# A change to a kernel

A Trainium2 kernel in raw Bass. Each change is traced through the code before it is run; then its result is given, and at the end why.

## The inputs

From the reference program:

~~~python
D_MODEL = 1024
BATCH = 1
SEQ = 512
DEPTH = 1
N_META = 16
ATT_HEADS = 8
ATT_HEAD_DIM = D_MODEL // 16
ATT_WIDTH = ATT_HEADS * ATT_HEAD_DIM
KV_LATENT = D_MODEL // 8
IDX_HEADS = 4
IDX_DIM = D_MODEL // 16
TOPK_MAX = 256
Q_BLOCK = 128
ML_HEADS = 4
ML_V_DIM = D_MODEL // 8
ML_QK_DIM = ML_V_DIM // 2
ML_WIDTH = ML_HEADS * ML_V_DIM
ML_CHUNK = 64
CONV_WIDTH = 4
GATE_SOFTCAP = 15.0
M_INIT = -1e30
D_FF = ((8 * D_MODEL // 3 + 255) // 256) * 256
LN_EPS = 1e-5
IN_SIZES = (ATT_WIDTH, KV_LATENT, IDX_HEADS * IDX_DIM, IDX_DIM, IDX_HEADS,
            2 * ML_HEADS * ML_QK_DIM, ML_WIDTH, ML_WIDTH, ML_HEADS, ML_HEADS)
D_IN = sum(IN_SIZES)
kernel_name = "hymba_dsa_mlstm_macaron_deepnorm"
_drawn_inputs = setup_inputs
def setup_inputs(seed: int = 0) -> dict:
    key = jax.random.key(seed)
    ks = jax.random.split(key, 24)
    beta = (8 * DEPTH) ** -0.25
    f32 = jnp.float32
    def nrm(k, shape, scale):
        return jax.random.normal(k, shape, f32) * scale
    return {
        "x": nrm(ks[0], (BATCH, SEQ, D_MODEL), 1.0),
        "meta_tokens": nrm(ks[1], (N_META, D_MODEL), 1.0),
        "ln1_g": 1.0 + nrm(ks[2], (DEPTH, D_MODEL), 0.02),
        "ln1_b": nrm(ks[3], (DEPTH, D_MODEL), 0.02),
        "ffn1_w_gate": nrm(ks[4], (DEPTH, D_MODEL, D_FF), D_MODEL ** -0.5),
        "ffn1_w_up": nrm(ks[5], (DEPTH, D_MODEL, D_FF), D_MODEL ** -0.5),
        "ffn1_w_down": nrm(ks[6], (DEPTH, D_FF, D_MODEL), D_FF ** -0.5 * beta),
        "w_in": nrm(ks[7], (DEPTH, D_MODEL, D_IN), D_MODEL ** -0.5),
        "w_uk": nrm(ks[8], (DEPTH, ATT_HEADS, ATT_HEAD_DIM, KV_LATENT), ATT_HEAD_DIM ** -0.5),
        "w_uv": nrm(ks[9], (DEPTH, ATT_HEADS, KV_LATENT, ATT_HEAD_DIM), KV_LATENT ** -0.5),
        "kv_norm_g": 1.0 + nrm(ks[10], (DEPTH, KV_LATENT), 0.02),
        "conv_w": nrm(ks[11], (DEPTH, CONV_WIDTH, 2 * ML_HEADS * ML_QK_DIM), CONV_WIDTH ** -0.5),
        "b_igate": nrm(ks[12], (DEPTH, ML_HEADS), 0.1),
        "b_fgate": jnp.linspace(3.0, 6.0, ML_HEADS, dtype=f32)[None, :] + nrm(ks[13], (DEPTH, ML_HEADS), 0.1),
        "ml_norm_g": 1.0 + nrm(ks[14], (DEPTH, ML_WIDTH), 0.02),
        "w_out": nrm(ks[15], (DEPTH, D_MODEL, D_MODEL), D_MODEL ** -0.5 * beta),
        "ln2_g": 1.0 + nrm(ks[16], (DEPTH, D_MODEL), 0.02),
        "ln2_b": nrm(ks[17], (DEPTH, D_MODEL), 0.02),
        "ffn2_w_gate": nrm(ks[18], (DEPTH, D_MODEL, D_FF), D_MODEL ** -0.5),
        "ffn2_w_up": nrm(ks[19], (DEPTH, D_MODEL, D_FF), D_MODEL ** -0.5),
        "ffn2_w_down": nrm(ks[20], (DEPTH, D_FF, D_MODEL), D_FF ** -0.5 * beta),
        "ln3_g": 1.0 + nrm(ks[21], (DEPTH, D_MODEL), 0.02),
        "ln3_b": nrm(ks[22], (DEPTH, D_MODEL), 0.02),
    }
def setup_inputs(seed=0):
    import zlib
    import numpy as np
    out = dict(_drawn_inputs(seed))
    spreads = {}
    factors = {'kv_norm_g': 8.0,
     'b_igate': 64.0,
     'ml_norm_g': 44.838,
     'ln2_g': 2.832,
     'ln2_b': 2.835,
     'ln3_g': 7.568,
     'ln3_b': 7.78}
    for name, (base, spread) in spreads.items():
        noise = np.random.default_rng([zlib.crc32(name.encode()), seed]).standard_normal(out[name].shape)
        drawn = base * np.exp(spread * noise) if base else spread * noise
        out[name] = __import__('jax').numpy.asarray(drawn.astype(out[name].dtype))
    for name, factor in factors.items():
        out[name] = (out[name] * factor).astype(out[name].dtype)
    return out
~~~

## The kernel

This version passes the check below. Parts that the changes do not touch are left out, as marked.

~~~python
from contextlib import ExitStack
import numpy as np
import concourse.bass as bass
from concourse import mybir
F32 = mybir.dt.float32
F32R = mybir.dt.float32r
ALU = mybir.AluOpType
ACT = mybir.ActivationFunctionType
AX = mybir.AxisListType
P = 128
D = 1024
KT = D // P
N_META = 16
SEQ = 512
T = N_META + SEQ
HT = T // 2
D_FF = 2816
FT = D_FF // P
ATT_H, ATT_D, LAT = 8, 64, 128
IDX_H = 4
TOPK = min(256, SEQ // 4)
ML_H, ML_DV = 4, 128
CONV = 4
SOFTCAP = 15.0
EPS = 1e-5
ALPHA = 2.0 ** 0.25
IDX_SCALE = IDX_H ** -0.5 * 64 ** -0.5
ATT_SCALE = ATT_D ** -0.5
K_SCALE = 64 ** -0.5
START = [0] + [N_META + P * j for j in range(4)]
ROWS = [N_META] + [P] * 4
NT = len(START)
END = [s + r for s, r in zip(START, ROWS)]
C_QA, C_CKV, C_QI, C_KI, C_WI = 0, 512, 640, 896, 960
C_QK, C_V, C_O, C_IF = 964, 1476, 1988, 2500
S_KI, S_WI, S_IF = 128, 192, 248
UW = 2048
HALF_W = UW // 2
HALF_FT = FT // 2
HALF_SEQ = SEQ // 2
DOWN_W = HALF_FT * P
FFN_UNITS = FT + 2 * KT
MIX_UNITS = 14
UNIT0 = {0: 0, 2: FFN_UNITS + MIX_UNITS}
MIX0 = FFN_UNITS
# ... lines 46 to 51 stand in the diff
V_MLG, V_CONV = 32, 36
NV = V_CONV + CONV * 4
WARM_START, WARM_NORM = 10, 32
MASKED, TAKEN, UNPICKED = -2.0e38, -3.0e38, -1.0e30
ABSENT = 3.2e38
DROPS = END[1] - TOPK
def build(nc, a, out):
    ctx = ExitStack()
    with ctx:
        def sb(name, shape, dt=F32, scope=ctx):
            return scope.enter_context(nc.sbuf_tensor(name, shape, dt))
        def sem(name):
            return ctx.enter_context(nc.semaphore(name))
        ps = ctx.enter_context(nc.psum_tensor("ps", [P, 8, 512], F32))
        def pair(b):
            return ps[:, b:b + 2, 0:HT]
        x = sb("x", [P, KT, T])
        wraw = sb("wraw", [P, 2, UW])
        whi = sb("whi", [P, 2, UW], F32R)
        wlo = sb("wlo", [P, 2, UW], F32R)
        sil = sb("sil", [P, 2, T])
        ht = sb("ht", [P, 2, T])
        ident = sb("ident", [P, P])
        mean_w = sb("mean_w", [P, P])
        vec = sb("vec", [P, NV])
        vrows = sb("vrows", [NV, P])
        zsum, ssum = ht[:, 0, :], ht[:, 1, :]
        def cols(v, p):
            return halves(v) if p == 0 else v[:, N_META:T]
        def flat(v, p):
            return v if p == 0 else v[:, N_META:T]
        def bank(b, p):
            return pair(b) if p == 0 else ps[:, b, :]
        def moving(v, p):
            if p == 0:
                return [(e, HT, v[:, e * HT:(e + 1) * HT]) for e in range(2)]
            return [(0, SEQ, v[:, N_META:T])]
        def halves(v):
            return v.rearrange("p (b n) -> p b n", b=2)
        split_scope = ExitStack()
        xh = sb("xh", [P, KT, T], F32R, split_scope)
        xl = sb("xl", [P, KT, T], F32R, split_scope)
        with ExitStack() as s:
            xin = sb("xin", [P, NT, D], F32, s)
        with ExitStack() as s:
            hh = sb("hh", [P, FT, T], F32R, s)
            hl = sb("hl", [P, FT, T], F32R, s)
        with ExitStack() as s:
            qi = sb("qi", [P, 4, T], F32, s)
            qa = sb("qa", [P, 4, T], F32, s)
            ql = sb("ql", [P, ATT_H, T], F32, s)
            ct = sb("ct", [P, T], F32, s)
            cs = sb("cs", [P, NT, 256], F32, s)
            wuk = sb("wuk", [P, 4, LAT], F32, s)
            wuv = sb("wuv", [P, ATT_H, ATT_D], F32, s)
            qk = sb("qk", [P, 4, T], F32, s)
            upad = sb("upad", [P, 4 * (T + CONV - 1)], F32, s)
            v1 = sb("v1", [P, NT, ML_H, VW], F32, s)
            sg = sb("sg", [P, 4, T], F32, s)
            sc = sb("sc", [P, sum(END[1:])], F32, s)
            rows = sb("rows", [P, 2, T], F32, s)
            kvg = sb("kvg", [P, LAT], F32, s)
            bg = sb("bg", [P, 8], F32, s)
            wi = sb("wi", [P, NT, IDX_H], F32, s)
            gate = sb("gate", [P, NT, 8], F32, s)
            gate2 = sb("gate2", [P, NT, 4], F32, s)
            tok = sb("tok", [P, NT, 12], F32, s)
            top8 = sb("top8", [P, 2, 8], F32, s)
            keep8 = sb("keep8", [P, 2, 8], F32, s)
            crms = sb("crms", [P, 2, NT], F32, s)
            smax = sb("smax", [P, NT, ATT_H], F32, s)
            nmax = sb("nmax", [P, NT, ATT_H], F32, s)
            rsum = sb("rsum", [P, NT, ATT_H], F32, s)
            rinv = sb("rinv", [P, NT, ATT_H], F32, s)
            bst = sb("bst", [P, ML_H * 4, 6], F32, s)
            mv = sb("mv", [P, ML_H * 4, 2], F32, s)
            mls = sb("mls", [P, 3, ML_H * 4], F32, s)
        split_scope.close()
        with ExitStack() as s:
            zrow = sb("zrow", [P, 4, D], F32, s)
            gb = sb("gb", [P, 2, D], F32, s)
        bst3 = sil[:, 0, 0:4 * KT * 6].rearrange("p (j n) -> p j n", j=4)
        mv3 = sil[:, 0, 192:200].rearrange("p (j n) -> p j n", j=4)
        sd3, rstd3 = sil[:, 0, 200:204], sil[:, 0, 204:208]
        SC_OFF = [None] + [sum(END[1:j]) for j in range(1, NT)]
        kit = qi[:, 2, :]
# ... lines 138 to 144 stand in the diff
        qs = wt_flat[:, 6 * P + 2 * SEQ:6 * P + 4 * SEQ].rearrange("p (c q) -> p c q", c=2)
        st = wt_flat[:, 6 * P + 4 * SEQ:6 * P + 4 * SEQ + 8 * VW].rearrange("p (j c v) -> p j c v", j=4, c=2)
        qi_flat = qi[:, :, :].rearrange("p c t -> p (c t)")
        wts = qi_flat[:, 0:4 * SEQ].rearrange("p (j g q) -> p j g q", j=4, g=ML_H)
        place = (0, 2, 1, 3)
        kw = sil[:, :, :].rearrange("p e t -> p (e t)")[:, 0:1024].rearrange("p (i f) -> p i f", i=4)
        e_arg, k_arg = sil[0:4, 0, :], sil[0:4, 1, :]
        up = upad[:, :].rearrange("p (c t) -> p c t", c=4)
        nums = upad[:, 0:ML_H * 4 * VW].rearrange("p (h j v) -> p h j v", h=ML_H, j=4)
        pbuf = [qi[:, :, :], upad[:, 0:4 * T].rearrange("p (h t) -> p h t", h=4)]
        pt_flat = v1[:, :, :, :].rearrange("p j h v -> p (j h v)")
        qk_flat = qk[:, :, :].rearrange("p c t -> p (c t)")
        olt = [qk_flat[:, g * 512:(g + 1) * 512] for g in range(2)]
        yatt = qk_flat[:, 1024:1536]
        ig_row, lf_row = ht[0:4, 0, :], ht[0:4, 1, :]
        def yml(h):
            return (ht if h < 2 else rows)[:, h % 2, N_META:T]
        b_row, m_row = rows[0:4, 0, :], rows[0:4, 1, :]
        cmat = cs[:, :, 0:LAT]
        x_split = sem("x_split")
        const_ready = sem("const_ready")
        rows_in = [sem(f"rows_in{c}") for c in range(2)]
        vrows_in = sem("vrows_in")
        x_turned = sem("x_turned")
        vec_turned = sem("vec_turned")
        vec_ready = sem("vec_ready")
        x_copied = sem("x_copied")
        xin_hi = sem("xin_hi")
        raw_in = [sem("raw_in0"), sem("raw_in1")]
        gate0_in = sem("gate0_in")
        gate0_hi = sem("gate0_hi")
        gate0_lo = sem("gate0_lo")
        w_hi = sem("w_hi")
        w_lo = sem("w_lo")
        w_used = sem("w_used")
        F = []
        for p in range(3):
            names = ["gate_done", "silu_done", "mul_done", "hh_done", "hl_done"] if p != 1 else []
            names += ["z_done"]
            if p != 2:
                names += ["sq_done", "sums_done", "zsum_done", "stats_done", "mu2_done", "var_done", "varc_done",
                          "sd_done", "rstd_done", "sub_done", "norm_done", "hi_done", "aff_done", "split_done"]
            F.append({n: sem(f"{n}{p}") for n in names})
        half_done = sem("half_done")
        proj_evac = sem("proj_evac")
# ... lines 190 to 238 left out
        yml_lo = sem("yml_lo")
        ql_done = sem("ql_done")
        ql_ready = sem("ql_ready")
        s_done = sem("s_done")
        s_masked = sem("s_masked")
        nmax_ready = sem("nmax_ready")
        p_ready = sem("p_ready")
# ... lines 246 to 248 left out
        pv_step = sem("pv_step")
        ol_ready = sem("ol_ready")
        y_done = sem("y_done")
        y_ready = sem("y_ready")
        yt_turned = sem("yt_turned")
        ya_hi = sem("ya_hi")
        ya_lo = sem("ya_lo")
# ... lines 256 to 267 left out
        def landed(u, s, late):
            return 16 * u + (32 - 16 * s + (16 if late and s else 0))
# ... lines 270 to 283 left out
        def _(sp):
            w_in = kview(a["w_in"])
            w_out = kview(a["w_out"])
            def load_inputs(c):
                w = slice(c * (D // 2), (c + 1) * (D // 2))
                sp.dma_start(xin[0:N_META, 0, w], a["meta_tokens"][:, w]).then_inc(rows_in[c], 16)
                sp.dma_start(xin[:, 1:NT, w], a["x"][0].rearrange("(j p) d -> p j d", p=P)[:, :, w]).then_inc(rows_in[c], 16)
# ... lines 291 to 332 left out
            def mixer():
                for n in range(MIX_UNITS):
# ... lines 335 to 345 left out
                    if n < N_PROJ:
# ... lines 347 to 349 left out
                    else:
                        src = w_out[:, :, (n - N_PROJ) * 256:(n - N_PROJ + 1) * 256]
# ... lines 352 to 376 left out
        def _(pool):
# ... lines 378 to 391 left out
            def sums(p):
# ... lines 393 to 395 left out
                else:
                    pool.wait_ge(nm_spread, ML_H)
                    pool.wait_ge(tok_turned, 1)
                    pool.wait_ge(yml_lo, ML_H)
# ... lines 400 to 426 left out
            def mixer():
# ... lines 428 to 447 left out
                for j in range(1, NT):
# ... lines 449 to 474 left out
                mix_lo(N_PROJ)
                causal_mask(NT - 1)
                for h in range(ML_H):
                    pool.wait_ge(yml_hi, h + 1)
                    pool.tensor_tensor(xl[:, 4 + h, N_META:T], yml(h), xh[:, 4 + h, N_META:T].bitcast(F32),
                                       ALU.subtract)\
                        .then_inc(yml_lo, 1)
                mix_lo(N_PROJ + 1)
# ... lines 483 to 490 left out
        def _(act):
# ... lines 492 to 496 left out
            def hi(u, s, width, late, first=False):
                act.wait_ge(raw_in[s], landed(u, s, late))
# ... lines 499 to 513 left out
            def ffn(p):
                s, u0, late = F[p], UNIT0[p], p > 0
# ... lines 516 to 523 left out
                hi(u0 + 2, 0, UW, late)
                hidden(1, 1, True)
                with act.Fori(1, FT // 2 - 1) as i:
                    for e in range(2):
                        hi(2 * i + (u0 + 1 + e), 1 - e, UW, late)
                        hidden(2 * i + e, e, False)
                hi(u0 + FT - 1, 1, UW, late)
                hidden(FT - 2, 0, False)
                hi(u0 + FT, 0, DOWN_W, late)
                hidden(FT - 1, 1, False)
                hi(u0 + FT + 1, 1, DOWN_W, late)
                hi(u0 + FT + 2, 0, DOWN_W, late)
                with act.Fori(0, KT // 2 - 1) as i:
                    for e in range(2):
# ... lines 538 to 540 left out
                        hi(2 * m + (u0 + FT + 3), 1, DOWN_W, late)
                        hi(2 * m + (u0 + FT + 4), 0, DOWN_W, late)
# ... lines 543 to 546 left out
                hi(u0 + FT + 15, 1, DOWN_W, late)
                if p == 0:
                    hi(MIX0, 0, UW, late)
# ... lines 550 to 585 left out
            def mixer():
# ... lines 587 to 603 left out
                for k in range(4 * (NT - 1)):
# ... lines 605 to 642 left out
                def decays(h):
                    act.wait_ge(nm_spread, h + 1)
                    for j in range(1, NT):
# ... lines 646 to 653 left out
                                       ACT.Copy).then_inc(num_copied, 1)
                qk_out(4)
                act.wait_ge(tok_turned, 1)
                tt = ps[:, 6, 0:NT * 12].rearrange("p (j e) -> p j e", e=12)
                act.activation(tok[:, :, 0:4], tt[:, :, 0:4], ACT.Copy, scale=-1.0).then_inc(tok_ready, 1)
                act.activation(tok[:, :, 4:12], tt[:, :, 4:12], ACT.Exp).then_inc(tok_ready, 1)
                act.wait_ge(tok_ready, 2)
                for c, b in ((0, 4), (1, 7)):
                    act.wait_ge(esp_spread, c + 1)
                    act.activation(esp[:, c, :], ps[:, b, :], ACT.Exp).then_inc(esp_ready, 1)
                qk_out(5)
                decays(0)
                for c in range(4):
                    silu_qk(c)
                decays(1)
                v_out(6, 0)
                v_out(6, 1)
                decays(2)
                decays(3)
                v_out(7, 0)
                v_out(7, 1)
                o_out(16)
                o_out(17)
                hi(MIX0 + 10, 0, UW, True)
                copy_num(1)
                copy_num(2)
                o_out(18)
                copy_num(3)
                copy_num(4)
                o_out(19)
                mlstm_sd()
                for h in range(ATT_H):
                    act.wait_ge(ql_done, h + 1)
                    act.activation(ql[:, h, N_META:T], ps[:, 4 + h % 4, :], ACT.Copy).then_inc(ql_ready, 1)
                attention()
                for m in range(KT):
                    square(1, m, m % 2)
                    if m in LATE_UNITS:
                        hi(MIX0 + LATE_UNITS[m], LATE_UNITS[m] % 2, UW, True)
                hi(UNIT0[2] + 1, 1, UW, True)
            def mlstm_sd():
                act.wait_ge(ml_var, 1)
                act.activation(mls[:, 0, :], mls[:, 0, :], ACT.Sqrt).then_inc(ml_sd, 1)
            def mlstm_hi(h):
                act.wait_ge(yml_ready, h + 1)
# ... lines 699 to 705 stand in the diff
                        h = 4 * g + q
                        act.wait_ge(nmax_ready, k + 1)
                        if q == 0 and G >= 2:
                            act.wait_ge(pt_turned, TP0[G - 1])
                        if q == 0 and G == 1:
                            act.wait_ge(hn_turned, ML_H)
                        act.activation(pbuf[G % 2][:, q, 0:n], sil[:, k % 2, 0:n], ACT.Exp,
                                       bias=nmax[:, j, h:h + 1], scale=ATT_SCALE,
                                       accum_out=rsum[:, j, h:h + 1]).then_inc(p_ready, 1)
                def copy_odd(G, tiles):
                    for i in tiles:
                        t = TP0[G] + i
                        if t % 2 == 1:
                            act.wait_ge(pt_turned, t + 1)
                            if t >= 2:
                                act.wait_ge(pv_step, t - 1)
                            act.activation(pt_flat[0:ROWS[i], 512:1024], ps[0:ROWS[i], 1, :], ACT.Copy)\
                                .then_inc(pt_odd, 1)
                late = None
                for G in range(GROUPS + 1):
                    for half in range(2):
                        if G < GROUPS:
                            exps(G, (2 * half, 2 * half + 1))
                        if half == 0:
                            if G >= 1:
                                copy_odd(G - 1, (0, 1))
                        if (G, half) in ((0, 1), (1, 0)):
                            for h in (2 * G, 2 * G + 1):
                                mlstm_hi(h)
# ... lines 735 to 754 stand in the diff
            ffn(0)
            norm(0)
            mixer()
            norm(1)
            ffn(2)
            last_rows(0)
            last_rows(1)
        @block.tensor
        def _(pe):
            def split_product(s, col, k, b, first, last, data, p=0, passes=(0, 1, 2)):
                w_h, w_l = whi[:, s, col:col + P], wlo[:, s, col:col + P]
                a_h, a_l = data
                for n, (w, v) in enumerate(((w_h, a_h), (w_l, a_h), (w_h, a_l))):
                    if n in passes:
                        for e, width, mov in moving(v[:, k, :], p):
                            mm = pe.matmul(ps[:, b + e, 0:width], w, mov, start=(first and n == 0), stop=(last and n == 2))
                return mm
            X = (xh, xl)
            def turn(k):
                b = 4 + 2 * (k % 2)
                if k >= 2:
                    pe.wait_ge(x_copied, k - 1)
                if k % 4 == 0:
                    pe.wait_ge(rows_in[k // 4], 16 * 2)
                for j in range(NT):
                    dst = ps[:, b, START[j]:END[j]] if j < 4 else ps[:, b + 1, 0:P]
                    tp = pe.transpose(dst, xin[0:ROWS[j], j, k * P:(k + 1) * P], ident[0:ROWS[j], 0:ROWS[j]])
                tp.then_inc(x_turned, 1)
            def ffn(p):
                s, u0 = F[p], UNIT0[p]
                x_hi, x_ready = (xin_hi, x_split) if p == 0 else (F[1]["hi_done"], F[1]["split_done"])
                def first_unit(ks, ms):
                    for k in ks:
                        for passes, done in (((0, 1), x_hi), ((2,), x_ready)):
                            pe.wait_ge(done, k + 1)
                            for m in ms:
                                mm = split_product(0, m * KT * P + k * P, k, 2 * m, k == 0, k == KT - 1, X, p, passes)
                                if k == KT - 1 and passes == (2,):
                                    mm.then_inc(w_used if m else s["gate_done"], 1)
                if p == 0:
                    pe.wait_ge(const_ready, 2)
                    keep_warm(WARM_START)
                    for k in range(4):
                        turn(k)
                    pe.wait_ge(gate0_lo, 1)
# ... lines 800 to 924 left out
            def unit_v(n):
# ... lines 926 to 928 left out
                for j in range(NT):
# ... lines 930 to 935 left out
            def mixer():
# ... lines 937 to 952 left out
                for c in range(2):
                    for j in range(NT):
# ... lines 955 to 963 left out
                for k in range(4 * (NT - 1)):
# ... lines 965 to 981 left out
                pe.wait_ge(relu_done, 4 * (NT - 1))
                pe.wait_ge(c_ready, 1)
                for j in range(NT):
# ... lines 985 to 988 left out
                def turn_rows(src, b):
                    for j in range(NT):
# ... lines 991 to 1000 left out
                for j in range(NT):
# ... lines 1002 to 1034 left out
                for n in range(N_PROJ, MIX_UNITS):
                    for c in range(2):
                        if (n, c) > (N_PROJ + 1, 0):
                            out_product(n, c, MLSTM_K, True)
                        if (n, c) == (N_PROJ, 0):
                            pe.wait_ge(ya_lo, NT - 1)
                        out_product(n, c, ATT_K, False)
            MLSTM_K, ATT_K = (4, 5, 6, 7), (0, 1, 2, 3)
            def out_product(n, c, ks, first):
                m = 2 * (n - N_PROJ) + c
                s = (MIX0 + n) % 2
                if first:
                    pe.wait_ge(w_lo, MIX0 + n + 1)
                    if m >= 4:
                        pe.wait_ge(F[1]["z_done"], m - 3)
                for k in ks:
                    mm = split_product(s, k * 256 + c * P, k, 4 + m % 4, first and k == ks[0], not first and k == ks[-1], X, 1)
                if not first:
                    mm.then_inc(w_used if c else half_done, 1)
# ... lines 1054 to 1078 left out
            def state_steps():
                pe.wait_ge(kw_ready, 4)
                pe.wait_ge(proj_evac, 16)
                for i in range(4):
                    for h in range(ML_H):
# ... lines 1084 to 1086 left out
                                       v1[0:ROWS[i], i, h, :], start=True, stop=True)
                    mm.then_inc(inc_done, 1)
            def scores(j):
                if j == 1:
                    pe.wait_ge(arg_done, 16)
                else:
                    pe.wait_ge(wt_ready, j - 1)
                for h in range(ML_H):
                    r0 = 64 * (h % 2)
                    mm = pe.matmul(ps[:, 5 + h % 2, (h // 2) * P:(h // 2 + 1) * P], qk[r0:r0 + 64, 2 + h // 2, START[j]:END[j]],
                                   qk[r0:r0 + 64, h // 2, START[j]:END[j]], start=True, stop=True)
                mm.then_inc(s_turned, 1)
            def numerators(j):
                pe.wait_ge(wt_ready, j)
                if j == 1:
                    pe.wait_ge(st_ready, 1)
                    pe.wait_ge(qs_ready, 2)
                for p in range(2):
                    for h in (2 * p, 2 * p + 1):
                        if j > 1 and p == 0:
                            pe.wait_ge(num_copied, 2 * (j - 1) - 1 + h)
                        pe.matmul(ps[:, 4 + 3 * (h % 2), p * VW:(p + 1) * VW], wts[:, j - 1, place[h], :], v1[:, j, h, :],
                                  start=True, stop=False)
                    for h in (2 * p, 2 * p + 1):
                        r0 = 64 * (h % 2)
                        mm = pe.matmul(ps[:, 4 + 3 * (h % 2), p * VW:(p + 1) * VW], qs[r0:r0 + 64, p, (j - 1) * P:j * P],
                                       st[r0:r0 + 64, j - 1, p, :], start=False, stop=True)
                        if p == 1:
                            mm.then_inc(num_done, 1)
            def lat_queries():
                pe.wait_ge(wt_ready, 4)
                pe.wait_ge(par_in, 16 * 5)
                for h in range(ATT_H):
                    r0 = 64 * (h % 2)
                    if h in (0, 3):
                        pe.wait_ge(num_copied, 8 - (h == 0))
                    if h >= 4:
                        pe.wait_ge(ql_ready, h - 3)
                    pe.matmul(ps[:, 4 + h % 4, :], wuk[r0:r0 + 64, h // 2, :], qa[r0:r0 + 64, h // 2, N_META:T],
                              start=True, stop=True).then_inc(ql_done, 1)
            def turn_mlstm(heads):
                pe.wait_ge(proj_evac, 2 * N_PROJ)
                for h in heads:
                    pe.wait_ge(hn_ready, h + 1)
                    for j in range(4):
                        mm = pe.transpose(ps[:, h, j * P:(j + 1) * P], nums[:, h, j, 0:ML_DV], ident[:, :])
# ... lines 1133 to 1139 stand in the diff
                    if k >= 2:
                        pe.wait_ge(s_masked, k - 1)
                    parts = 1 if n <= 512 else 2
                    w = n // parts
                    for e in range(parts):
                        mm = pe.matmul(ps[:, 4 + 2 * (k % 2) + e, 0:w], ql[:, h, START[j]:END[j]],
                                       ct[:, e * w:(e + 1) * w], start=True, stop=True)
                    mm.then_inc(s_done, 1)
                def turn(G, i):
                    t = TP0[G] + i
                    if i == 0:
                        pe.wait_ge(p_ready, 4 * G + 4)
                    if t >= 2:
                        pe.wait_ge(pt_even if t % 2 == 0 else pt_odd, t // 2)
                    for q in range(4):
                        mm = pe.transpose(ps[0:ROWS[i], t % 2, q * P:(q + 1) * P], pbuf[G % 2][:, q, START[i]:END[i]],
                                          ident[:, :])
                    mm.then_inc(pt_turned, 1)
                def weigh(G, i):
                    t = TP0[G] + i
                    pe.wait_ge(pt_even if t % 2 == 0 else pt_odd, t // 2 + 1)
# ... lines 1161 to 1183 stand in the diff
                                scores(4 * G + q)
                        if G == 0:
                            turn_mlstm((2 * half, 2 * half + 1))
                        if half == 0:
                            if G == 1:
                                pe.wait_ge(yml_ready, 2)
                            if late is not None:
                                project(late)
                            if G >= 1:
                                turn(G - 1, 0)
                                turn(G - 1, 1)
                    if G >= 1:
                        if G == 1:
                            pe.wait_ge(yml_ready, ML_H)
                        for i in range(last_tile + 1):
                            if 2 <= i + 1 <= last_tile:
                                turn(G - 1, i + 1)
# ... lines 1201 to 1210 stand in the diff
                out_product(N_PROJ + 1, 0, MLSTM_K, True)
            ffn(0)
            stats(0)
            keep_warm(WARM_NORM)
            mixer()
            stats(1)
            keep_warm(WARM_NORM)
            ffn(2)
        @block.vector
        def _(dve):
            n_dv = [0]
            def link(ins):
                n_dv[0] += 1
                ins.then_inc(dv, 1)
                dve.wait_ge(dv, n_dv[0])
            def lo(u, s, width):
                dve.wait_ge(w_hi, u + 1)
                dve.tensor_tensor(wlo[:, s, 0:width], wraw[:, s, 0:width], whi[:, s, 0:width].bitcast(F32), ALU.subtract)\
                    .then_inc(w_lo, 1)
            def inputs():
                for k in range(KT):
                    b = 4 + 2 * (k % 2)
                    if k in (3, 4):
                        w = slice(0, HALF_W) if k == 3 else slice(HALF_W, UW)
                        dve.wait_ge(gate0_hi if k == 3 else w_hi, 1)
                        dve.tensor_tensor(wlo[:, 0, w], wraw[:, 0, w], whi[:, 0, w].bitcast(F32), ALU.subtract)\
                            .then_inc(gate0_lo if k == 3 else w_lo, 1)
                    dve.wait_ge(x_turned, k + 1)
                    dve.tensor_copy(x[:, k, 0:END[3]], ps[:, b, 0:END[3]])
                    dve.tensor_copy(x[:, k, END[3]:T], ps[:, b + 1, 0:P]).then_inc(x_copied, 1)
            def residual(p, m, b, c):
                if p == 1:
                    filled(dve, 2 * N_PROJ + m)
                else:
                    dve.wait_ge(w_used, 2 * m + (UNIT0[p] + FT + 2))
                z = cols(x[:, m, :], p)
                if p == 2 and not (isinstance(m, int) and m < 2):
                    dve.wait_ge(z_turned, m - 1)
                dve.scalar_tensor_tensor(ht[:, b // 2, N_META:T] if p == 2 else z, bank(b, p), c, z, ALU.mult, ALU.add)\
                    .then_inc(F[p]["z_done"], 1)
            def ffn(p):
                s, u0 = F[p], UNIT0[p]
                def hidden(f, e):
                    dve.wait_ge(w_used, f + (u0 + 1))
                    dve.wait_ge(s["silu_done"], f + 1)
# ... lines 1256 to 1382 left out
            def index_scores():
# ... lines 1384 to 1386 left out
                dve.tensor_tensor(gate[:, :, :], cs[:, :, S_IF:S_IF + 8], bg[:, :].unsqueeze(1).broadcast_to([P, NT, 8]), ALU.add)\
                    .then_inc(gate_in, 1)
                sq = qk_flat[:, 0:NT * LAT].rearrange("p (j c) -> p j c", j=NT)
# ... lines 1390 to 1395 left out
                link(dve.tensor_tensor(cmat, cmat, crms[:, 0, :].unsqueeze(2).broadcast_to([P, NT, LAT]), ALU.mult))
                dve.tensor_tensor(cmat, cmat, kvg[:, :].unsqueeze(1).broadcast_to([P, NT, LAT]), ALU.mult).then_inc(c_ready, 1)
                for k in range(4 * (NT - 1)):
# ... lines 1399 to 1426 left out
            def gate_rows():
# ... lines 1428 to 1441 left out
                for j in range(1, NT):
                    dve.tensor_scalar(e_arg[:, START[j]:END[j]], lf_row[:, START[j]:END[j]], m_row[:, START[j] - 1:START[j]],
                                      None, ALU.add)
                for j in range(NT):
# ... lines 1446 to 1466 left out
            def decayed_keys():
                for i in range(4):
# ... lines 1469 to 1471 left out
                    dve.scalar_tensor_tensor(kw[0:R, i, :].rearrange("p (h d) -> p h d", h=ML_H),
                                             kt.rearrange("p (h d) -> p h d", h=ML_H), K_SCALE,
                                             tok[0:R, i, 8:12].unsqueeze(2).broadcast_to([R, ML_H, 64]),
# ... lines 1475 to 1488 left out
            def mlstm():
                def weights(j):
                    dve.wait_ge(s_turned, j)
                    if j == 1:
                        dve.wait_ge(wt_masked, ML_H)
                    d = wts[:, j - 1, :, :].rearrange("p (b c) q -> p b (c q)", b=2)
                    dve.scalar_tensor_tensor(d, ps[:, 5:7, 0:2 * P], K_SCALE, d, ALU.mult, ALU.mult).then_inc(wt_ready, 1)
                for j, r0, r1 in ((1, 5, 7), (2, 7, 10), (3, 10, 13), (4, 13, TOPK // 8)):
                    weights(j)
                    select(4, r0, r1)
                mlstm_norm()
            def mlstm_norm():
                for j in range(4):
                    dve.wait_ge(num_copied, 2 * (j + 1))
                    for h in range(ML_H):
                        dve.bn_stats(bst[:, h * 4 + j, :], nums[:, h, j, 0:ML_DV]).then_inc(dv, 1)
                        n_dv[0] += 1
                dve.wait_ge(dv, n_dv[0])
                for q in range(ML_H * 4):
                    dve.bn_aggr(mv[:, q, :], bst[:, q, :]).then_inc(dv, 1)
                    n_dv[0] += 1
                dve.wait_ge(dv, n_dv[0])
                hj = lambda v: v.rearrange("p (h j) -> p h j", h=ML_H)
                em = tok[:, :, :].rearrange("p j e -> p e j")[:, 4:8, 1:NT]
                den = nums[:, :, :, ML_DV]
                link(dve.scalar_tensor_tensor(hj(mls[:, 0, :]), den, -1.0, den, ALU.mult, ALU.max))
                link(dve.tensor_tensor(hj(mls[:, 0, :]), hj(mls[:, 0, :]), em, ALU.max))
                link(dve.reciprocal(mls[:, 1, :], mls[:, 0, :]))
                link(dve.tensor_tensor(mls[:, 0, :], mls[:, 1, :], mls[:, 1, :], ALU.mult))
                link(dve.tensor_tensor(mls[:, 0, :], mls[:, 0, :], mv[:, :, 1], ALU.mult))
                dve.tensor_scalar(mls[:, 0, :], mls[:, 0, :], EPS, None, ALU.add).then_inc(ml_var, 1)
                dve.wait_ge(ml_sd, 1)
                link(dve.reciprocal(mls[:, 2, :], mls[:, 0, :]))
                link(dve.tensor_tensor(mls[:, 2, :], mls[:, 2, :], mls[:, 1, :], ALU.mult))
            def normed_mlstm(heads):
                for h in heads:
                    for j in range(4):
                        q = h * 4 + j
                        v = nums[:, h, j, 0:ML_DV]
                        ins = dve.tensor_scalar(v, v, mv[:, q, 0:1], mls[:, 2, q:q + 1], ALU.subtract, ALU.mult)
                    ins.then_inc(hn_ready, 1)
            def gated_mlstm(heads):
                for h in heads:
                    dve.wait_ge(hn_turned, h + 1)
                    g = vec[:, V_MLG + h:V_MLG + h + 1]
                    dve.scalar_tensor_tensor(yml(h), ps[:, h, :], g, sg[:, h, N_META:T], ALU.mult, ALU.mult)\
# ... lines 1535 to 1541 stand in the diff
                        dve.wait_ge(p_ready, k - 1)
                    if h == 0:
                        dve.wait_ge(mask_ready, j)
                    dst, msk = (like_keys(v, n) for v in (sil[:, k % 2, 0:n], sc[:, SC_OFF[j]:SC_OFF[j] + n]))
                    dve.tensor_tensor_reduce(dst, keys(P, n, 4 + 2 * (k % 2)), msk, 1.0, -3.0e38, ALU.add, ALU.max,
                                             smax[:, j, h:h + 1]).then_inc(s_masked, 1)
# ... lines 1548 to 1564 stand in the diff
                late = None
                def copy_even(G, tiles):
                    for i in tiles:
                        t = TP0[G] + i
                        if t % 2 == 0:
                            dve.wait_ge(pt_turned, t + 1)
                            if t >= 2:
# ... lines 1572 to 1578 stand in the diff
                                masked(4 * G + q)
                        if (G, half) == (0, 0):
                            normed_mlstm((2, 3))
                        if (G, half) in ((0, 1), (1, 0)):
                            gated_mlstm((2 * G, 2 * G + 1))
                        if half == 0:
                            if late is not None:
                                normalise(late)
                            if G >= 1:
                                copy_even(G - 1, (0, 1))
                    if G >= 1:
# ... lines 1590 to 1596 stand in the diff
            ffn(0)
            norm(0)
            lo(MIX0 + 1, 1, UW)
            index_scores()
            drop_lowest()
            gate_rows()
            lo(MIX0 + 5, 1, UW)
            select(2)
            convolve((0, 1))
            select(3, 0, 6)
            convolve((2, 3))
            decayed_queries()
            select(3, 6)
            decayed_keys()
            select(4, 0, 5)
            states()
            mlstm()
            attention()
            for m in range(KT):
                residual(1, m, 4 + m % 4, 1.0 / ALPHA)
                if m in LATE_UNITS:
                    lo(MIX0 + LATE_UNITS[m], LATE_UNITS[m] % 2, UW)
            norm(1)
            lo(UNIT0[2] + 1, 1, UW)
            ffn(2)
            norm_rows()
_INS = ["x", "meta_tokens", "ln1_g", "ln1_b", "ffn1_w_gate", "ffn1_w_up", "ffn1_w_down", "w_in", "w_uk", "w_uv",
        "kv_norm_g", "conv_w", "b_igate", "b_fgate", "ml_norm_g", "w_out", "ln2_g", "ln2_b",
        "ffn2_w_gate", "ffn2_w_up", "ffn2_w_down", "ln3_g", "ln3_b"]
def kernel(**inputs):
    import concourse.bacc as _bacc
    from concourse.bass_utils import run_bass_kernel_spmd as _run
    nc = _bacc.Bacc("TRN2", target_bir_lowering=False, num_devices=1)
    arrays, aps = {}, {}
    for name in _INS:
        v = np.ascontiguousarray(inputs[name])
        arrays[f"in_{name}"] = v
        aps[name] = nc.dram_tensor(f"in_{name}", v.shape, mybir.dt.from_np(v.dtype), kind="ExternalInput").ap()
    out = nc.dram_tensor("out_0", (1, SEQ, D), F32, kind="ExternalOutput").ap()
    build(nc, aps, out)
    r = _run(nc, [arrays], core_ids=[0])
    return r.results[0]["out_0"]
~~~

## The check

Each version is built for the chip and then run in the instruction-level simulator with its race detector on. The run must end, and the outputs must be finite and agree with the reference within bounds. A version can fail by a data race, a semaphore race, a deadlock, NaN or inf, wrong values, a read of memory that it has not written, or a refusal by the build. The simulator fills memory that was never written with NaN and refuses most reads of bytes that still belong to an earlier tile.

## Change 1, to the kernel above

~~~diff
--- before.py
+++ after.py
@@ -46,6 +46,7 @@
 N_PROJ = 10
 LATE_UNITS = {1: 12, 3: 13, 5: 14}
 GROUPS = 2 * (NT - 1)
+ATT_ORDER = (4, 3, 2, 1)
 VW = ML_DV + 2
 V_G = [0, 16]
 V_B = [8, 24]
@@ -138,7 +139,7 @@
         wt_flat = ql[:, :, :].rearrange("p h t -> p (h t)")
         TP0 = [0]
         for G in range(GROUPS):
-            TP0.append(TP0[-1] + G // 2 + 2)
+            TP0.append(TP0[-1] + ATT_ORDER[G // 2] + 1)
         sel = wt_flat[:, 0:4 * P]
         selp = wt_flat[:, 4 * P:6 * P]
         esp = wt_flat[:, 6 * P:6 * P + 2 * SEQ].rearrange("p (c q) -> p c q", c=2)
@@ -699,7 +700,7 @@
                 act.activation(xh[:, 4 + h, N_META:T], yml(h), ACT.Copy).then_inc(yml_hi, 1)
             def attention():
                 def exps(G, qs):
-                    j, g = 1 + G // 2, G % 2
+                    j, g = ATT_ORDER[G // 2], G % 2
                     n = END[j]
                     for q in qs:
                         k = 4 * G + q
@@ -735,20 +736,21 @@
                         if (G, half) == (2, 1):
                             hi(MIX0 + 11, 1, UW, True)
                     if G >= 1:
-                        j, g = 1 + (G - 1) // 2, (G - 1) % 2
-                        copy_odd(G - 1, range(2, j + 1))
+                        n, g = 1 + (G - 1) // 2, (G - 1) % 2
+                        copy_odd(G - 1, range(2, ATT_ORDER[n - 1] + 1))
                         act.wait_ge(pv_step, TP0[G])
                         if G - 1 >= 2:
-                            act.wait_ge(y_done, j - 1)
+                            act.wait_ge(y_done, n - 1)
                         act.activation(olt[g], ps[:, 3, :], ACT.Copy).then_inc(ol_ready, 1)
                         if late is not None:
                             att_hi(late)
                             late = None
                         if g == 1:
-                            late = j
+                            late = n
                 att_hi(NT - 1)
-            def att_hi(j):
-                act.wait_ge(yt_turned, j)
+            def att_hi(n):
+                j = ATT_ORDER[n - 1]
+                act.wait_ge(yt_turned, n)
                 act.activation(xh[:, 0:4, START[j]:END[j]], ps[:, 2, :].rearrange("p (c r) -> p c r", c=4),
                                ACT.Copy).then_inc(ya_hi, 1)
             input_hi()
@@ -1133,7 +1135,7 @@
                     mm.then_inc(hn_turned, 1)
             def attention():
                 def scores(k):
-                    j, h = 1 + k // ATT_H, k % ATT_H
+                    j, h = ATT_ORDER[k // ATT_H], k % ATT_H
                     n = END[j]
                     if k < 3:
                         pe.wait_ge(ql_ready, (5, 7, ATT_H)[k])
@@ -1161,23 +1163,27 @@
                     if i == 0 and G >= 1:
                         pe.wait_ge(ol_ready, G)
                     pe.matmul(ps[:, 3, :], cmat[0:ROWS[i], i, :], pt_flat[0:ROWS[i], (t % 2) * 512:(t % 2 + 1) * 512],
-                              start=(i == 0), stop=(i == 1 + G // 2)).then_inc(pv_step, 1)
-                def project(j):
-                    pe.wait_ge(ol_ready, 2 * j)
-                    if j >= 2:
-                        pe.wait_ge(ya_lo, j - 1)
+                              start=(i == 0), stop=(i == ATT_ORDER[G // 2])).then_inc(pv_step, 1)
+                def project(n):
+                    pe.wait_ge(ol_ready, 2 * n)
+                    if n >= 2:
+                        pe.wait_ge(ya_lo, n - 1)
                     for h in range(ATT_H):
                         mm = pe.matmul(ps[:, 2, h * ATT_D:(h + 1) * ATT_D], olt[h // 4][:, (h % 4) * P:(h % 4 + 1) * P],
                                        wuv[:, h, :], start=True, stop=True)
                     mm.then_inc(y_done, 1)
-                def turn_y(j):
-                    pe.wait_ge(y_ready, j)
+                def turn_y(n):
+                    pe.wait_ge(y_ready, n)
                     for c in range(4):
                         mm = pe.transpose(ps[:, 2, c * P:(c + 1) * P], yatt[:, c * P:(c + 1) * P], ident[:, :])
                     mm.then_inc(yt_turned, 1)
                 late = None
                 for G in range(GROUPS + 1):
-                    last_tile = 1 + (G - 1) // 2
+                    last_tile = ATT_ORDER[(G - 1) // 2]
+                    if G == GROUPS:
+                        pe.wait_ge(yml_lo, ML_H)
+                        pe.wait_ge(s_masked, ATT_H * (NT - 1))
+                        out_product(N_PROJ, 0, MLSTM_K, True)
                     for half in range(2):
                         if G < GROUPS:
                             for q in (2 * half, 2 * half + 1):
@@ -1201,10 +1207,7 @@
                             weigh(G - 1, i)
                         if late is not None:
                             turn_y(late)
-                        late = last_tile if (G - 1) % 2 else None
-                pe.wait_ge(yml_lo, ML_H)
-                pe.wait_ge(s_masked, ATT_H * (NT - 1))
-                out_product(N_PROJ, 0, MLSTM_K, True)
+                        late = 1 + (G - 1) // 2 if (G - 1) % 2 else None
                 project(late)
                 out_product(N_PROJ, 1, MLSTM_K, True)
                 turn_y(late)
@@ -1535,7 +1538,7 @@
                         .then_inc(yml_ready, 1)
             def attention():
                 def masked(k):
-                    j, h = 1 + k // ATT_H, k % ATT_H
+                    j, h = ATT_ORDER[k // ATT_H], k % ATT_H
                     n = END[j]
                     dve.wait_ge(s_done, k + 1)
                     if k >= 2:
@@ -1548,17 +1551,19 @@
                     dve.wait_ge(s_masked, k + 1)
                     dve.tensor_scalar(nmax[:, j, h:h + 1], smax[:, j, h:h + 1], -ATT_SCALE, None, ALU.mult)\
                         .then_inc(nmax_ready, 1)
-                def normalise(j):
-                    dve.wait_ge(p_ready, ATT_H * j)
+                def normalise(n):
+                    j = ATT_ORDER[n - 1]
+                    dve.wait_ge(p_ready, ATT_H * n)
                     link(dve.reciprocal(rinv[:, j, :], rsum[:, j, :]))
-                    dve.wait_ge(y_done, j)
-                    if j >= 2:
-                        dve.wait_ge(yt_turned, j - 1)
+                    dve.wait_ge(y_done, n)
+                    if n >= 2:
+                        dve.wait_ge(yt_turned, n - 1)
                     dve.tensor_tensor(yatt.rearrange("p (h d) -> p h d", h=ATT_H),
                                       ps[:, 2, :].rearrange("p (h d) -> p h d", h=ATT_H),
                                       rinv[:, j, :].unsqueeze(2).broadcast_to([P, ATT_H, ATT_D]), ALU.mult).then_inc(y_ready, 1)
-                def att_lo(j):
-                    dve.wait_ge(ya_hi, j)
+                def att_lo(n):
+                    j = ATT_ORDER[n - 1]
+                    dve.wait_ge(ya_hi, n)
                     dve.tensor_tensor(xl[:, 0:4, START[j]:END[j]], ps[:, 2, :].rearrange("p (c r) -> p c r", c=4),
                                       xh[:, 0:4, START[j]:END[j]].bitcast(F32), ALU.subtract).then_inc(ya_lo, 1)
                 normed_mlstm((0, 1))
@@ -1572,7 +1577,7 @@
                                 dve.wait_ge(pv_step, t - 1)
                             dve.tensor_copy(pt_flat[0:ROWS[i], 0:512], ps[0:ROWS[i], 0, :]).then_inc(pt_even, 1)
                 for G in range(GROUPS + 1):
-                    last_tile = 1 + (G - 1) // 2
+                    last_tile = ATT_ORDER[(G - 1) // 2]
                     for half in range(2):
                         if G < GROUPS:
                             for q in (2 * half, 2 * half + 1):
@@ -1590,7 +1595,7 @@
                         copy_even(G - 1, range(2, last_tile + 1))
                         if late is not None:
                             att_lo(late)
-                        late = last_tile if (G - 1) % 2 else None
+                        late = 1 + (G - 1) // 2 if (G - 1) % 2 else None
                 normalise(late)
                 att_lo(late)
             inputs()
~~~

### Trace

1. Hunks in order.
- `ATT_ORDER = (4, 3, 2, 1)` is a new constant: query tiles are taken largest first.
- `TP0` becomes the running sum of `ATT_ORDER[G // 2] + 1`. It indexes `pt_turned`, `pv_step`, `pt_even` and `pt_odd`.
- ACT `exps`: `j` comes from `ATT_ORDER`. Touches `sil`, `pbuf`, `nmax`, `rsum`, `p_ready`.
- ACT loop and `att_hi`: counts use the ordinal `n`, columns use `j`. Touches bank 3, bank 2, `xh`, `y_done`, `yt_turned`.
- PE `scores`: `j` comes from `ATT_ORDER`. Touches banks 4 to 7, `ql`, `ct`, `ql_ready`, `s_done`.
- PE `weigh`, `project`, `turn_y`: the stop tile and ordinal counts. Banks 2 and 3.
- PE loop: `last_tile`, and `out_product(N_PROJ, 0, ...)` with its two waits moved to the top of the trip `G == GROUPS`.
- DVE `masked`, `normalise`, `att_lo`, `last_tile`, `late`: the same split of ordinal and tile.

2. `TP0` and the group lengths. The tiles are 4,4,3,3,2,2,1,1, so `TP0` = 0,5,10,14,18,21,24,26,28. `weigh(G, i)` runs i = 0..`last_tile`, with `last_tile = ATT_ORDER[(G - 1) // 2]`. For group 0 that is i = 0..4 with t = 0..4, five `pv_step` increments, matching `act.wait_ge(pv_step, TP0[G])` = 5 at G = 1. For the last group (7), t = 26, 27 and the wait is 28. At G = 0 the index is -1 // 2 = -1, which gives 1, legal and unused behind `if G >= 1`. The stop flag `i == ATT_ORDER[G // 2]` falls on the last i. The counts agree.

3. Is `pbuf` still free when rewritten? `exps(2)` writes buffer 0 after `pt_turned >= TP0[1]` = 5, which is all five transposes of group 0. `exps(1)` writes `upad`, which holds `nums`, after `hn_turned >= ML_H`, so every read of `nums` by `turn_mlstm` is finished. Its full 528 columns are used now, and that wait covers all heads. The wait closes this place.

4. Masks. At k = 0 `masked` waits `mask_ready` for `j` = 4. The pool issues `causal_mask(NT - 1)` after `mix_lo(N_PROJ)`; the ACT side of that unit, `hi(MIX0 + 10, 0, UW, True)`, precedes `attention()`, and tile 4's selection ends in DVE's `mlstm()`, also earlier. Nothing printed makes the mask wait on attention. For the later tiles 3, 2, 1 the wait is already met. The bodies of `causal_mask` are left out.

5. The first score products. `scores(k)` writes `ps[:, 4 + 2 * (k % 2) + e, 0:w]` with `parts = 1 if n <= 512 else 2`. In the old order k = 0 had j = 1, n = END[1] = 144, one part, bank 4. Now k = 0 has j = 4, n = END[4] = 16 + 512 = 528, two parts of w = 264: banks 4 and 5. k = 1 writes banks 6 and 7. Does anything still hold banks 5 and 7?

6. The earlier users of those banks are the latent queries: `pe.matmul(ps[:, 4 + h % 4, :], ...)` for h = 0..7, drained by ACT with
`act.activation(ql[:, h, N_META:T], ps[:, 4 + h % 4, :], ACT.Copy).then_inc(ql_ready, 1)`.
So h = 4 lies in bank 4, h = 5 in bank 5, h = 6 in bank 6, h = 7 in bank 7. The drain of h = 5 raises `ql_ready` to 6, and that of h = 7 raises it to 8.

7. The guard before the scores is unchanged: `pe.wait_ge(ql_ready, (5, 7, ALL))` in effect, written `(5, 7, ATT_H)[k]`. For k = 0 it is 5: h = 4 has left bank 4, but h = 5 need not have left bank 5. The second part (e = 1) then writes `ps[:, 5, 0:264]` with `start=True` while ACT may still be reading bank 5, columns 0 to 511, for `ql` head 5. For k = 1 the wait is 7: h = 6 has left bank 6, while bank 7 with h = 7 needs 8. The second part of k = 1 writes `ps[:, 7, 0:264]`. The constants 5 and 7 fit one-bank scores only.

8. Could another wait order it? `if k >= 2: pe.wait_ge(s_masked, k - 1)` does not apply to k = 0 or 1. In `lat_queries` the last waits are `ql_ready, h - 3`, at most 4 for h = 7. `turn_mlstm` comes after the two scores of its half. The PE's first matmul (e = 0) into bank 4 is PE-only and waits on nothing from ACT. The Trainium skill's page on PSUM says TensorE writes land in issue order, which orders h = 5's product before the score product but says nothing for ACT's read. The call order between `lat_queries` and `attention` is in left-out lines; no printed line there waits for `ql_ready` 6.

9. What follows from it? At `ql_ready` = 5 ACT has only just finished head 4 and the head 5 copy of 512 columns is the next ACT instruction. PE is released at that same moment and reaches bank 5 after one 264-column product. The same skill page says that TensorE writing and ScalarE reading one bank and quadrant at once is a collision, with wrong data to the reader. Even if the copy finished first, no semaphore orders the two accesses.

10. The remaining places. `pe.wait_ge(s_masked, k - 1)` guards a pair from k = 2 on: scores(2) reuses banks 4, 5 after `masked(0)`, so it is ordered. `out_product(N_PROJ, 0, ...)` at G = 8 writes bank 4 after all 32 `s_masked`; its `yml_lo` wait depends on `mlstm_hi`, issued by ACT at G = 0 and 1, so no cycle. `project(n)` waits `ol_ready` 2n and `ya_lo` n - 1; `normalise(n)` waits `p_ready` 8n; all are ordinals. `weigh` of group 0 in bank 3 comes after `yml_ready, ML_H`, and `turn` in banks 0, 1 after `yml_ready, 2`; neither depends on the tile.

11. Weighing. No hang is visible: step 10's waits are met by earlier increments. The fault of steps 5 to 9 is at the first score product of attention, before any later effect; it is an unordered PSUM access in every schedule, since the wait count of 5 never covers bank 5's reader. The forecast is a data race, PE against ACT on bank 5 (and again on bank 7). Wrong values could follow, but the race is met first.

Verdict before the run: it fails with a data race (chance of passing: 4 in 100).

### Result

The version failed with a data race.

~~~text
PsumBankConflict: PSUM bank conflict (core 0): PE WRITE(ps) and the earlier Activation READ(ps) both use PSUM bank 5, partitions 0-31, and nothing orders them: the earlier instruction is Activation instruction #217 and engine PE is only synchronized with Activation instructions through #216.
Prior Instruction I-950 : ACT Activation wait:S[ql_done]>=6 out=[dt.float32@ql_set+2656:[[4224, 128], [1, 512]]] in=[dt.float32@ps_set+2560:[[4096, 128], [1, 512]], 0, 1, 0] func=ActivationFunctionType.Copy  update:S[ql_ready]++1
Current Instruction I-3492 :  PE Matmult out=[dt.float32@ps_set+2560:[[4096, 128], [1, 264]]] in=[dt.float32@ct_set+264:[[528, 128], [1, 264]], dt.float32@ql_set+400:[[4224, 128], [1, 128]]] start_tensor_calc=True stop_tensor_calc=True tile_size=(128, 128) tile_position=(0, 0)  update:S[s_done]++1
~~~

## Trying a fix

Steps 5 to 8 found this: PE's 264-column write to bank 5 is `scores(0)` with e = 1, and Activation #217 is the head 5 drain, synchronized only through #216. A repair must require `ql_ready` 6 for k = 0 and, for bank 7, 8 for k = 1.

~~~diff
--- before.py
+++ after.py
@@ -1139,5 +1139,5 @@
                     n = END[j]
                     if k < 3:
-                        pe.wait_ge(ql_ready, (5, 7, ATT_H)[k])
+                        pe.wait_ge(ql_ready, (6, ATT_H, ATT_H)[k])
                     if k >= 2:
                         pe.wait_ge(s_masked, k - 1)
~~~

Count 6 includes the drain of bank 5 and count 8 that of bank 7, so both two-bank products follow their readers. ACT issues all eight drains before `attention()` and they need only `ql_done`, so no cycle appears. No space is added. The remaining risk is a second fault hidden behind this one, for instance in left-out mask or storage code now first met with tile 4; the printed counts of the reordered groups agree. Chance of passing: 88 in 100.

The patched version passed the check.

The pass confirms the patched wait, in the simulator; the patched version was not run on a chip. The patch cures the fault and keeps all of the change. It asks slightly more than the first parts of `scores(0)` and `scores(1)` need: those lie in banks 4 and 6, for which counts 5 and 7 are enough. No run tested the value for k = 1 alone; the two-part write to bank 7 requires it. The third wait now repeats the second.

## Why change 1 failed

The deciding rule, from the Trainium skill's PSUM page, is that two engines must be kept apart by bank × quadrant; TensorE writing while ScalarE reads raises a hardware error and returns wrong data.

In the kernel before the change k = 0 and 1 had n = 144, one part each, in banks 4 and 6; n = 528 came first at k = 24, after the wait for all eight at k = 2. A chip is exposed whenever the two overlap; not run.

The trace in hindsight. Steps 5 to 7 decided it.

Step 8 is false in "is PE-only and waits on nothing from ACT": the first part follows `pe.wait_ge(ql_ready, ...)`, which at k = 0 waits for 5 increments by ACT.

Step 4 rested on the left-out body of `causal_mask`, step 8 on an unprinted call order. The second place named, bank 7 at k = 1, is not in the message, and no run stopped there. The patched version's pass settles, in the simulator, the doubts about masks, counts and the moved `out_product`.

To carry over. When a reorder or a new tile size changes which PSUM banks a product covers, recompute those banks, and check that the waits before the product reach the last earlier access by another engine to each of them, in the quadrants that the product writes.
